# A change to a kernel

A Trainium2 kernel in Tile. Each change is traced through the code before it is run; then its result is given, and at the end why.

## The inputs

From the reference program:

~~~python
D_MODEL = 1024
BATCH = 1
SEQ = 128
DEPTH = 2
DEC_BATCH = 1
DEC_SEQ = 2048
PAST_LEN = 256
GRID_W = 64
HEAD_DIM = 64
BRANCH_W = D_MODEL // 4
POOL_WINDOWS = (2, 4, 8, 16)
POOL_GROUP_W = BRANCH_W // len(POOL_WINDOWS)
NAT_HEADS = BRANCH_W // HEAD_DIM
NAT_ROWS = 8
NAT_COLS = 16
CONV_WIDTH = 31
GQA_HEADS = BRANCH_W // HEAD_DIM
GQA_KV_HEADS = GQA_HEADS // 2
ROPE_THETA = 10000.0
Q_BLOCK = 128
LN_EPS = 1e-5
RMS_EPS = 1e-6
NEG_INF = -1e30
DEEPNORM_ALPHA = (2 * DEPTH) ** 0.25
DEEPNORM_BETA = (8 * DEPTH) ** -0.25
IN_SPLITS = (BRANCH_W, BRANCH_W,
             BRANCH_W, BRANCH_W, BRANCH_W, BRANCH_W,
             BRANCH_W, BRANCH_W, BRANCH_W,
             GQA_HEADS * HEAD_DIM, GQA_KV_HEADS * HEAD_DIM, GQA_KV_HEADS * HEAD_DIM, BRANCH_W)
IN_WIDTH = sum(IN_SPLITS)
SPLIT_POINTS = tuple(np.cumsum(IN_SPLITS)[:-1].tolist())
kernel_name = 'hybrid_diffusion_prefix_step'
~~~

The reference program's inputs, by name, type and shape:

~~~text
x_prompt: float32 [1, 128, 1024]
x_sample: float32 [1, 2048, 1024]
c: float32 [1, 1024]
cache_nat_k: float32 [1, 2, 256, 4, 64]
cache_nat_v: float32 [1, 2, 256, 4, 64]
cache_gqa_k: float32 [1, 2, 256, 2, 64]
cache_gqa_v: float32 [1, 2, 256, 2, 64]
c_ctx: float32 [1024]
w_mod: float32 [2, 1024, 3072]
b_mod: float32 [2, 3072]
w_in: float32 [2, 1024, 3072]
b_in: float32 [2, 3072]
pool_w: float32 [2, 4, 64, 64]
pool_scale: float32 [2, 256]
nat_bias: float32 [2, 4, 15, 31]
q_norm: float32 [2, 64]
k_norm: float32 [2, 64]
conv_w: float32 [2, 31, 256]
conv_b: float32 [2, 256]
conv_ln_g: float32 [2, 256]
conv_ln_b: float32 [2, 256]
conv_pw: float32 [2, 256, 256]
w_out: float32 [2, 1024, 1024]
b_out: float32 [2, 1024]
ln_g: float32 [2, 1024]
ln_b: float32 [2, 1024]
~~~

## The kernel

This version passes the check below. Parts that the changes do not touch are left out, as marked.

~~~python
from contextlib import ExitStack, contextmanager
import numpy as np
import concourse.bass as bass
import concourse.tile as tile
from concourse import mybir
F32 = mybir.dt.float32
F32R = mybir.dt.float32r
AF = mybir.ActivationFunctionType
ALU = mybir.AluOpType
AX = mybir.AxisListType
PSUM = bass.MemoryType.PSUM
DRAM = bass.MemoryType.DRAM
# ... lines 13 to 28 left out
NAT_ORDER = [1, 2, 0, 3, 4, 5, 7, 6]
# ... lines 30 to 58 left out
class Later:
# ... lines 60 to 63 left out
    def add(self, delay, fn):
        self.q.append((self.n + delay, self.seq, fn))
# ... lines 66 to 80 left out
class Lane:
    def __init__(self):
        self.gens = []
    def add(self, g, soon=False):
        if soon and self.gens:
            self.gens.insert(1, g)
        else:
            self.gens.append(g)
    def step(self):
        while self.gens:
            try:
                next(self.gens[0])
                return True
            except StopIteration:
                self.gens.pop(0)
# ... lines 96 to 99 left out
class Kern:
# ... lines 101 to 104 left out
    def pool(self, name, bufs=1, space=None, side=None):
# ... lines 106 to 110 left out
        return self.tc.tile_pool(name=name, bufs=bufs, **kw)
    def sub(self, name, group, bufs, side):
        if group not in self.groups:
            self.groups[group] = ExitStack()
        return self.groups[group].enter_context(self.pool(name, bufs, None, side))
    def close(self, group):
        self.groups.pop(group).close()
    @contextmanager
    def banks(self, *parts):
        with ExitStack() as es:
            self.psum = {n: es.enter_context(self.pool("ps" + n, b, PSUM)) for n, b in parts}
            yield
# ... lines 123 to 129 left out
    def setup(self, cst, dr):
# ... lines 131 to 178 left out
        for l in range(DEPTH):
# ... lines 180 to 184 left out
            self.lv.append(u)
# ... lines 186 to 198 left out
    def startup(self):
        nc, A, v = self.nc, self.A, self.lv[0]
        self.h0, self.u0 = {}, {}
        with self.pool("m0w", 8, side="left") as wp, self.pool("m0x", 1, side="left") as xp, self.pool(
            "m0a", 2, side="left"
        ) as ap:
# ... lines 205 to 209 left out
            for q in range(4):
                ks = slice(2 * q, 2 * q + 2)
                wm = []
                for part in range(2):
                    w = wp.tile([128, 8, 256], F32, tag="wm", name="wm")
                    nc.sync.dma_start(w, A["w_mod0"][part * 4 + q])
                    wm.append(w)
# ... lines 217 to 233 left out
                bm = [v["bm"][:, part, ks].unsqueeze(2).to_broadcast([128, 2, 2]) for part in range(2)]
# ... lines 235 to 253 left out
    def open_mod(self):
        nc = self.nc
        pool = self.sub("modc", "p1pre", 1, "right")
# ... lines 257 to 268 left out
    def mod_late(self, l, parts):
        nc, A, v = self.nc, self.A, self.lv[l]
        for part in parts:
            for n in range(8):
# ... lines 273 to 278 left out
                yield
                yield
# ... lines 281 to 284 left out
                yield
# ... lines 286 to 296 left out
    def open_p1pre(self, l):
        self.wpa = self.sub(f"p1wa{l}", "p1pre", 1, "right")
        self.ws = self.sub(f"p1ws{l}", "p1pre", 2, "right")
        self.xs = self.sub(f"p1xs{l}", "p1pre", 2, "right")
        self.hp0 = self.sub(f"p1h0{l}", "p1pre", 2, "right")
    def phase1(self, l):
        P = lambda n, g, b, side: self.sub(f"p1{n}{l}", g, b, side)
        self.rp = P("r", "p1rms", 2, "left")
        self.c1, self.b4, self.e2 = P("c", "p1", 1, "right"), P("b4", "p1", 3, "right"), P("e2", "p1", 2, "right")
        self.b1, self.b2 = P("j1", "p1", 1, "right"), P("j2", "p1", 2, "right")
        self.hp, self.wpb = P("h", "p1", 1, "right"), P("wb", "p1", 1, "right")
# ... lines 308 to 321 left out
    def prep_h(self, l, c, low=None):
# ... lines 323 to 327 left out
        for k in range(8):
            x = self.xs.tile([128, 384], F32, tag="xs", name="xs", bufs=3)
# ... lines 330 to 365 left out
    def _phase1(self, l):
# ... lines 367 to 389 left out
        def tick(ins):
            self.later.tick()
            last.append(getattr(ins, "ins", ins))
# ... lines 393 to 404 left out
        for half in range(2):
            for b, (name, _) in enumerate(BLOCKS):
                if l == 0 and half == 0 and b == 2:
                    laneD.add(self.mod_late(0, [2]))
                whi, wlo = w.pop(b)
                for ci, c in enumerate(HALVES[half]):
# ... lines 411 to 414 left out
                    elif name in ("gkv", "gq", "nv"):
                        st = None
                        for t in range(n // 128):
# ... lines 418 to 421 left out
                            st = self.evac_tok(l, name, g0 // 128 + t, t, n // 128, p, st)
                            tick(ins)
                    else:
                        for m in range(2):
                            if self.u0:
                                p, ins = self.u0.pop((c, m))
# ... lines 428 to 479 left out
    def evac_ch(self, l, name, m, g0, n, p):
# ... lines 481 to 504 left out
        else:
# ... lines 506 to 518 left out
            for hh in range(2):
                for hl, x in enumerate((eh, el)):
                    for a, b, to, r, hc in segs:
                        w = (b - a) // hc
                        dst = S[name][hl, :, m * 2 + hh, to:to + 128 * hc if hc > 1 else to + w]
                        nc.sync.dma_start(
                            f32(dst.rearrange("p (s t) -> p s t", s=hc)[:, :, :w]),
                            f32(x[hh * 64:(hh + 1) * 64, a:b].rearrange("p (s t) -> p s t", s=hc)),
                        )
            if name == "nk" and g0 == 0:
                def tr(e=e):
                    pj = self.bank("d")
                    nc.tensor.transpose(pj[:, 0:128], e[:, 0:128], self.id)
                    o = self.e2.tile([128, 128], F32, tag="nko", name="nko", bufs=1)
# ... lines 533 to 536 left out
    def quads(g0, n):
        out, a = [], 0
        if g0 == 0:
            out.append((0, NPR, 0, 1, 1))
            a = NPR
        while a < n:
            t = g0 + a - NPR
            b = min(n, a + 256 - t % 256)
            out.append((a, b, NPR + t - t % 256 + t % 256 // 2, (b - a) // GRID_W, 2))
# ... lines 546 to 555 left out
    def evac_tok(self, l, name, tg, t, nt, p, st):
        nc, S, O = self.nc, self.S, self.O
        rows = slice(tg * 128, (tg + 1) * 128)
        if name == "nv":
            e = self.e2.tile([128, 256], F32, tag="nve", name="nve", bufs=1)
# ... lines 561 to 564 left out
            return st
        nh = 4 if name == "gq" else 2
        w = nh * 64
        if t == 0:
            st = self.rp.tile([128, 3, 256], F32, tag="qb", name="qb")
        off = 0 if name == "gq" else 256
        nc.vector.tensor_tensor(st[:, t, :w], p[:, :w], self.btok[:, off:off + w], op=ALU.add)
# ... lines 572 to 581 left out
        nc.scalar.activation(sq[:, :w], st[:, t, :w], AF.Square)
# ... lines 583 to 588 left out
        if t == nt - 1:
            self.rms(l, name, tg - t, nt, nh, st, rs)
        return st
    def rms(self, l, name, t0, nt, nh, qb, rs):
# ... lines 593 to 601 left out
        nc.vector.tensor_tensor(tab, tab, g.unsqueeze(1).to_broadcast([128, k, 64]), op=ALU.mult)
# ... lines 603 to 605 left out
        def s1():
            nc.scalar.activation(rs[:, :nt, :nh], rs[:, :nt, :nh], AF.Sqrt, bias=self.eps_rms, scale=1.0 / 64)
            nc.vector.reciprocal(rs[:, :nt, :nh], rs[:, :nt, :nh])
            nc.vector.tensor_tensor(
                q4, q4, rs[:, :nt, :nh].unsqueeze(3).to_broadcast([128, nt, nh, 64]), op=ALU.mult
            )
            t1 = self.rp.tile([128, 3, 256], F32, tag="t1", name="t1", bufs=1)
            t2 = self.rp.tile([128, 3, 256], F32, tag="t2", name="t2", bufs=1)
            v = [x[:, :nt, :w].rearrange("p t (h d) -> p t h d", d=64) for x in (t1, t2)]
            for i in range(2):
                cb = rp[:, :nt, i, :].unsqueeze(2).to_broadcast([128, nt, nh, 64])
# ... lines 617 to 622 left out
        def s2(t):
            tg = t0 + t
            rows = slice(tg * 128, (tg + 1) * 128)
            if name == "gq":
                qd = self.rp.tile([128, 4, 2, 64], F32R, tag="qd", name="qd")
                nc.scalar.activation(qd, q4[:, t].unsqueeze(2).to_broadcast([128, 4, 2, 64]), AF.Copy)
# ... lines 629 to 632 left out
                if tg == 0:
                    qp = self.rp.tile([128, 4, 2, 64], F32R, tag="qd", name="qp")
                    nc.vector.tensor_copy(qp, f32(ql).unsqueeze(2).to_broadcast([128, 4, 2, 64]))
# ... lines 636 to 651 left out
    def conv_job(self, l, half, laneB):
# ... lines 653 to 658 left out
        for c in range(2):
            while c == 1 and self.cx1_done < half:
                yield
# ... lines 662 to 666 left out
            yield
# ... lines 668 to 670 left out
            for k in range(1, CW):
# ... lines 672 to 674 left out
                yield
# ... lines 676 to 678 left out
    def conv_post(self, l, job, acc):
        nc, S, v = self.nc, self.S, self.lv[l]
        prompt, a, b, sz = job
        half = int(a >= 1008)
        n = b - a
        g0 = 0 if prompt else NPR + a
# ... lines 685 to 687 left out
        st = self.b1.tile([128, 4, 6], F32, tag="cst", name="cst")
        mv = self.b1.tile([128, 4, 2], F32, tag="cmv", name="cmv")
        while self.cg_done < half:
            yield
        gt = self.b1.tile([128, 2, 256], F32, tag="jg", name="jg")
        nc.sync.dma_start(gt[:, :, :n], S["gate"][512:768, g0:g0 + n].rearrange("(c p) t -> p c t", p=128))
        for i in range(nt):
# ... lines 695 to 697 left out
            nc.vector.bn_stats(st[:sz, i, :], pj[:sz, :256])
            nc.scalar.activation(zs[:sz, i, :], pj[:sz, :256], AF.Copy)
            nc.vector.bn_aggr(mv[:sz, i, :], st[:sz, i, :])
            if i < nt - 1:
                yield
        yield
        rs = self.b1.tile([128, 4], F32, tag="crs", name="crs")
        nc.scalar.activation(rs[:sz, :nt], mv[:sz, :nt, 1], AF.Sqrt, bias=self.eps_ln[:sz])
        nc.vector.reciprocal(rs[:sz, :nt], rs[:sz, :nt])
# ... lines 707 to 710 left out
        yield
        yield
        shi = self.b1.tile([128, 2, 256], F32R, tag="jhi", name="jhi")
        slo = self.b1.tile([128, 2, 256], F32R, tag="jlo", name="jlo")
        for c in range(2):
# ... lines 716 to 726 left out
            yield
        yield
        yield
        for m in range(2):
# ... lines 731 to 736 left out
            o = self.b2.tile([128, 256], F32, tag="jo", name="jo")
            nc.vector.tensor_tensor(o[:, :n], pj[:, :n], gt[:, m, :n], op=ALU.mult)
            nc.sync.dma_start(S["mix"][512 + m * 128:512 + (m + 1) * 128, g0:g0 + n], o[:, :n])
            yield
    def pool_jobs(self, l, half):
        nc, S, v = self.nc, self.S, self.lv[l]
        def load_x(job, c):
            prompt, a, b, _ = job
# ... lines 745 to 747 left out
            nc.sync.dma_start(x[:, :n + 16], (S["ax_p"] if prompt else S["ax_l"])[cs, a:b + 16])
# ... lines 749 to 751 left out
        yield
        for i, (job, c) in enumerate(items):
            x = nxt
            prompt, a, b, _ = job
            n, seq = b - a, NPR if prompt else L
            g0 = 0 if prompt else NPR + a
# ... lines 758 to 770 left out
            yield
# ... lines 772 to 790 left out
            yield
            yield
# ... lines 793 to 796 left out
            o = self.b2.tile([128, 256], F32, tag="jo", name="jo")
# ... lines 798 to 801 left out
            yield
    def open_p2c(self, l):
        nc, A, S = self.nc, self.A, self.S
        self.pc = self.sub(f"p2c{l}", "p2", 1, "left")
# ... lines 806 to 810 left out
        for kv in range(2):
            nc.vector.memset(f32(self.qlb[kv]), 0.0)
            nc.sync.dma_start(f32(self.k1[kv][:, :L]), f32(S["k1"][kv, :, NPR:]))
            ck = self.b2.tile([128, 256], F32, tag="jo", name="ck")
            nc.sync.dma_start(ck, A["gqa_kT"][l, kv])
            ch = self.b2.tile([128, 256], F32R, tag="jo", name="ch")
# ... lines 817 to 821 left out
        q1 = pool.tile([128, 4, 256], F32R, tag="q1", name="q1")
# ... lines 823 to 826 left out
    def maxpass(self, g):
        nc, S = self.nc, self.S
        pool = self.pq if g % 2 else self.pc
        q1 = self.q1t[g]
        q2 = pool.tile([128, 4, 256], F32R, tag="q2", name="q2")
        self.q2t[g] = q2
        for t in range(2):
# ... lines 834 to 838 left out
            mx = self.pc.tile([128, 4, 5], F32, tag=f"mx{t}", name="mx")
            for h in range(4):
                for i, c0 in enumerate(range(0, NK, 512)):
# ... lines 842 to 846 left out
                    r = nc.vector.tensor_reduce(mx[:, h, i:i + 1], p[:, :n], axis=AX.X, op=ALU.max)
                    self.lastmax = getattr(r, "ins", r)
                    if h < 3 or c0 + 512 < NK:
                        yield
            nc.vector.tensor_reduce(qlb[:, :, 64:65], mx, axis=AX.X, op=ALU.max, negate=True)
            yield
            yield
# ... lines 854 to 857 left out
            yield
    def phase2(self, l):
        P = lambda n, b: self.sub(f"p2{n}{l}", "p2", b, "left")
        self.pq, self.c1, self.b2, self.b4 = P("q", 1), P("s", 1), P("b2", 2), P("b4", 5)
        self.open_p3pre(l)
        with self.tc.manual_schedule(engines={mybir.EngineType.PE}):
            self._phase2(l)
        self.close("p2")
    def _phase2(self, l):
# ... lines 867 to 880 left out
        for g in range(NG):
            q1, q2 = self.q1t.pop(g), self.q2t.pop(g)
# ... lines 883 to 888 left out
            gt = self.b2.tile([128, 2, 256], F32, tag="gt", name="gt")
# ... lines 890 to 896 left out
            zd = self.b2.tile([128, 1024], F32, tag="zd", name="zd")
# ... lines 898 to 902 left out
                        s[:, kv * 512:(kv + 1) * 512], k1[kv][:, j * 128:(j + 1) * 128],
                        q1[:, 2 * kv:2 * kv + 2, :].rearrange("p h t -> p (h t)"), start=True, stop=False,
                    )
                return s
            def scores(j, s=None):
                if s is None:
                    s = scores1(j)
                for kv in range(2):
                    o = s[:, kv * 512:(kv + 1) * 512]
                    q = q2[:, 2 * kv:2 * kv + 2, :].rearrange("p h t -> p (h t)")
                    js = slice(j * 128, (j + 1) * 128)
                    if g == 0 and j < 4:
                        nc.tensor.matmul(o, k1[kv][0:64, js], q[0:64], start=False, stop=False)
                        nc.tensor.matmul(o, self.one[64:65, :], q[64:65], start=False, stop=True)
                    else:
                        nc.tensor.matmul(o, k2[kv][0:65, js], q[0:65], start=False, stop=True)
                e = self.b4.tile([128, 1024], F32, tag="e", name="e")
                nc.scalar.activation(e, s, AF.Exp)
                pt[j] = e
            def values(j):
                e = pt[j]
                for kv in range(2):
                    nc.tensor.matmul(
                        acc[kv * 64:(kv + 1) * 64, :], vv[:, j, kv * 64:(kv + 1) * 64], e[:, kv * 512:(kv + 1) * 512],
                        start=(j == 0), stop=(j == NCH - 1),
                    )
                if j % 3 == 2:
                    if j == 2:
                        nc.vector.tensor_copy(zd, e)
                    else:
                        nc.vector.tensor_tensor(zd, zd, e, op=ALU.add)
                elif j == 1:
                    nc.gpsimd.tensor_tensor(zp, pt[0], e, op=ALU.add)
                elif j > 1:
                    nc.gpsimd.tensor_tensor(zp, zp, e, op=ALU.add)
                if j != 0:
                    pt.pop(j)
                    pt.pop(0, None)
            def step(n):
                if nxt is not None and (g or j):
                    for _ in range(n):
                        next(nxt, None)
            ahead = [scores1(0), scores1(1)] if g == 0 else [None, None]
            for j in range(0, NCH + 2, 2):
                if j < NCH:
                    scores(j, ahead[0])
                    step(1)
                    scores(j + 1, ahead[1])
                    ahead = [None, None]
                    step(2)
                later.tick()
                if j > 0:
                    values(j - 2)
                    values(j - 1)
                step(2)
            if nxt is not None:
                for _ in nxt:
                    pass
            if g == 1:
                with self.tc.issue_after(self.lastload):
                    self.load_p3pre(l)
            accs = self.b2.tile([128, 512], F32, tag="accs", name="accs")
            nc.scalar.activation(accs, acc, AF.Copy)
            def fin1(zp=zp, zd=zd, gt=gt, accs=accs, c0=c0):
                for i in range(2):
                    h = slice(i * 512, (i + 1) * 512)
                    nc.vector.tensor_tensor(zd[:, h], zd[:, h], zp[:, h], op=ALU.add)
                later.add(1, lambda: fin2(zd, gt, accs, c0))
            def fin2(zd, gt, accs, c0):
                pz = self.third()
                for kv in range(2):
                    nc.tensor.matmul(
                        pz[kv * 64:(kv + 1) * 64, :], self.ones, zd[:, kv * 512:(kv + 1) * 512], start=True, stop=True
                    )
                rz = zd[:, 0:512]
                nc.scalar.activation(rz, pz, AF.Copy)
                nc.gpsimd.tensor_tensor(accs, accs, gt.rearrange("p h t -> p (h t)"), op=ALU.mult)
                for i in range(8):
                    later.add(1 + i, lambda cs=slice(i * 64, (i + 1) * 64): recip(rz[:, cs]))
                later.add(9, lambda: fin3(rz, accs, c0))
            def recip(x):
                with self.tc.issue_after(self.lastmax):
                    nc.vector.reciprocal(x, x)
            def fin3(rz, accs, c0):
                nc.gpsimd.tensor_tensor(accs, accs, rz, op=ALU.mult)
                for kv in range(2):
                    r = 768 + kv * 128
                    nc.sync.dma_start(
                        S["mix"][r:r + 128, c0:c0 + 256].rearrange("(h d) t -> d h t", d=64),
                        accs[kv * 64:(kv + 1) * 64].rearrange("p (h t) -> p h t", h=2),
                    )
            later.add(1, fin1)
        later.flush()
    def open_p3pre(self, l):
        nc, A, S = self.nc, self.A, self.S
        c1 = self.sub(f"p3c{l}", "p3", 1, "right")
        self.pnq = self.sub(f"p3q{l}", "p3", 2, "right")
        self.b3 = self.sub(f"p3b{l}", "p3", 3, "right")
        self.nk1 = c1.tile([128, 4, L], F32R, name="nk1")
        self.ck1 = c1.tile([128, 4, PAST], F32R, name="ck1")
        self.cvt = c1.tile([128, 2, 256], F32, name="cvt")
        self.bi = c1.tile([128, 4, 2 * NLOC + PAST], F32, name="bi")
        self.nq = {}
        self.nv = [c1.tile([128, 4, 256], F32, name=f"nv{e}") for e in range(2)]
    def load_p3pre(self, l):
        nc, A, S = self.nc, self.A, self.S
        nk1, ck1, cvt = self.nk1, self.ck1, self.cvt
        for q in range(4):
            cs = slice(q * 512, (q + 1) * 512)
            for hl in range(2):
                nc.sync.dma_start(
                    f32(nk1[hl * 64:(hl + 1) * 64, :, cs]), f32(S["nk"][hl, :, :, NPR + q * 512:NPR + (q + 1) * 512])
                )
        nc.sync.dma_start(self.bi, A["nat_bi"][l])
        nc.sync.dma_start(cvt, A["cache_nat_v"][l].rearrange("(c p) d -> p c d", p=128))
        cka = self.b4.tile([128, 4, PAST], F32, tag="e", name="cka")
        nc.sync.dma_start(cka, A["nat_kT"][l])
        chh = self.b4.tile([128, 4, PAST], F32R, tag="e", name="chh")
        nc.scalar.activation(chh, cka, AF.Copy)
        nc.scalar.activation(ck1[0:64], f32(chh[0:64]), AF.Copy)
        nc.gpsimd.tensor_tensor(ck1[64:128], cka[64:128], f32(chh[64:128]), op=ALU.subtract)
        for i in NAT_ORDER[:2]:
            self.load_nq(i)
        for e in range(2):
            nc.gpsimd.memset(self.nv[e], 0.0)
            self.load_nv(NAT_ORDER[0], e)
    def load_nq(self, i):
        nc, S = self.nc, self.S
        t = [self.pnq.tile([128, 4, 256], F32R, tag=f"q{j}", name=f"nq{j}") for j in range(2)]
        c0 = NPR + i * 256
        for hl in range(2):
            for d in range(2):
                nc.sync.dma_start(f32(t[hl][d * 64:(d + 1) * 64]), f32(S["nq"][hl, :, :, c0:c0 + 256]))
        self.nq[i] = t
    def rows_of(self, i):
        return (0, 8) if i == 0 else (ROWS - 8, 8) if i == ROWS // 4 - 1 else (4 * i - 4, 11)
    def nv_first(self, i):
        return 4 - (self.rows_of(i)[1] + 1) // 3
    def load_nv(self, i, e):
        nc, S = self.nc, self.S
        k0, nr = self.rows_of(i)
        src = S["nv"][NPR:, :].rearrange("(r c) d -> r c d", c=GRID_W)
        o = self.nv_first(i)
        for rr in range(3):
            if e == 0:
                j0, j1, r0, p0 = o, 4 if rr < 2 else 3, k0 + rr, rr * KC
            else:
                j0, j1, p0 = 1 if rr == 0 else 0, 4 - o, 8 + rr * KC
                r0 = k0 + 3 * j0 + rr - 1
            nc.sync.dma_start(
                self.nv[e][p0:p0 + KC, j0:j1, :],
                src[r0:r0 + 3 * (j1 - j0) - 2:3, e * (GRID_W - KC):e * (GRID_W - KC) + KC, :].rearrange("r c d -> c r d"),
            )
    def phase3(self, l):
# ... lines 1057 to 1063 stand in the diff
        nk1, ck1, cvt, bi = self.nk1, self.ck1, self.cvt, self.bi
        NT = ROWS // 4
        st = {}
        tiles = [(i, e) for i in NAT_ORDER for e in range(2)]
        edge = [("tile", 0), ("prompt", False), ("prompt", True), ("tile", NT - 1)]
        held = {}
        gates = {}
        def load_edge():
            if edge:
                kind, i = edge.pop(0)
                if kind == "tile":
                    b = self.be1.tile([128, 4, 2 * NEDGE + PAST], F32, tag="be", name="be")
                    nc.sync.dma_start(b, A["nat_be"][l, min(i, 1)])
                else:
                    b = self.load_prompt(i)
                held[kind, i] = b
        def begin(i, e):
            x = tiles.index((i, e))
            if e == 0:
                x = x // 2
                if x + 2 < NT:
                    self.load_nq(NAT_ORDER[x + 2])
                gates[i] = self.b2.tile([128, 2, 256], F32, tag="gt", name="gt")
                c0 = NPR + i * 256
                nc.sync.dma_start(gates[i], S["gate"][256:512, c0:c0 + 256].rearrange("(c p) t -> p c t", p=128))
            d = {"bias": held["tile", i] if d_edge(i) else bi, "v": self.nv[e]}
            d["q"] = [
                t[:, :, e * 128:(e + 1) * 128] for t in self.nq[i]
            ]
            d["z"] = self.b2.tile([128, 4], F32, tag="z", name="z")
            st[i, e] = d
        def d_edge(i):
            return i in (0, NT - 1)
        def scores(i, e, h):
            d = st[i, e]
            k0, nr = self.rows_of(i)
            q = d["q"]
            s = self.bank("d", (128, 1024))
            kk = nk1[:, h, :].rearrange("p (r c) -> p r c", c=GRID_W)[:, k0:k0 + nr, e * (GRID_W - KC):e * (GRID_W - KC) + KC]
            ctx = ck1[:, h, :]
            n = nr * KC
            parts = [(512 - n, kk, n), (512, ctx, PAST)] if e == 0 else [(512 - PAST, ctx, PAST), (512, kk, n)]
            o = parts[0][0]
            for c0, r, n in parts:
                nc.tensor.matmul(s[:, c0:c0 + n], q[0][:, h], r, start=True, stop=False)
                nc.tensor.matmul(s[:, c0:c0 + n], q[1][:, h], r, start=False, stop=True)
            p = self.b3.tile([128, NLOC + PAST], F32, tag="p", name="p")
            m = self.b3.tile([128, 2], F32, tag="m", name="m")
            n = nr * KC + PAST
            b0 = e * nr * KC
            nc.vector.tensor_tensor_reduce(
                p[:, :n], s[:, o:o + n], d["bias"][:, h, b0:b0 + n], 1.0, -3.0e38, ALU.add, ALU.max, m[:, 0:1]
            )
            nc.vector.tensor_scalar(m[:, 1:2], m[:, 0:1], -1.0, None, op0=ALU.mult)
            nc.scalar.activation(p[:, :n], p[:, :n], AF.Exp, bias=m[:, 1:2], accum_out=d["z"][:, h:h + 1])
            d["p", h] = p
        def chunks(i, e):
            nr = self.rows_of(i)[1]
            v, n, o = self.nv[e], (nr + 1) // 3, self.nv_first(i)
            if e == 0:
                out = [(3 * KC * j, v, o + j) for j in range(n)]
            else:
                out = [(PAST + nr * KC - 128 - 3 * KC * (n - 1 - j), v, j) for j in range(n)]
            return out + [((1 - e) * nr * KC + x * 128, cvt, x) for x in range(2)]
        def transp(i, e, h, part):
            d = st[i, e]
            p = d["p", h]
            ch = chunks(i, e)
            if part == 0:
                d["pT", h] = self.b3.tile([128, 6, 128], F32, tag="pT", name="pT")
            pT = d["pT", h]
            a, b = (0, len(ch) - 3) if part == 0 else (len(ch) - 3, len(ch))
            t = self.third((128, 4, 128))
            for c in range(a, b):
                nc.tensor.transpose(t[:, c - a, :], p[:, ch[c][0]:ch[c][0] + 128], self.id)
            if part == 0:
                nc.vector.tensor_copy(pT[:, a:b, :], t[:, :b - a, :])
            else:
                nc.scalar.activation(pT[:, a:b, :], t[:, :b - a, :], AF.Copy)
                d.pop(("p", h))
        def values(i, e, pr):
            d = st[i, e]
            if pr == 0:
                d["acc"] = self.bank("a", (128, 4, 128))
            ch = chunks(i, e)
            for c, (_, vt, ti) in enumerate(ch):
                for hh in range(2):
                    h = pr * 2 + hh
                    nc.tensor.matmul(
# ... lines 1153 to 1163 stand in the diff
                    start=True, stop=True,
                )
            gt = gates[i]
            acc = d["acc"].rearrange("p a (r c) -> p a r c", r=4)
            for x in (1, 0):
                for c in range(2):
                    g = gt[:, c, :].rearrange("p (r s c) -> p r s c", r=4, s=2)[:, :, e, :]
                    nc.vector.tensor_tensor(g, acc[:, 2 * x + c], g, op=ALU.mult)
            if e == 1:
                c0 = NPR + i * 256
                nc.sync.dma_start(S["mix"][256:512, c0:c0 + 256].rearrange("(c p) t -> p c t", p=128), gates.pop(i))
# ... lines 1175 to 1195 stand in the diff
                if pr == 1:
                    finish(i, e)
                    x = tiles.index((i, e))
                    if x + 2 < len(tiles):
# ... lines 1200 to 1208 stand in the diff
        b = self.be1.tile([128, 3072], F32, tag="be", name="pbuf")
        q = [b[:, i * 512:(i + 1) * 512].rearrange("p (h t) -> p h t", h=4) for i in range(2)]
        nkv = 2 if gqa else 4
        v = b[:, 1536:1536 + nkv * 64]
        k = b[:, 2048:2048 + nkv * 128].rearrange("p (h t) -> p h t", h=nkv)
        if not gqa:
            for hl in range(2):
                nc.sync.dma_start(k[hl * 64:(hl + 1) * 64], f32(S["nk"][hl, :, :, :NPR]))
                for d in range(2):
                    nc.sync.dma_start(q[hl][d * 64:(d + 1) * 64], f32(S["nq"][hl, :, :, :NPR]))
            nc.sync.dma_start(v, S["nv"][:NPR, :])
            r0 = 256
        else:
            nc.sync.dma_start(q[0], f32(S["qh"][:, :, :NPR]))
            nc.sync.dma_start(q[1], f32(S["qlp"]))
            nc.sync.dma_start(k, f32(S["k1"][:, :, :NPR].rearrange("v p t -> p v t")))
            nc.sync.dma_start(v, S["gv"][:NPR, :])
            r0 = 768
        gt = self.b2.tile([128, 2, 128], F32, tag="pgt", name="pgt", bufs=1)
        nc.sync.dma_start(gt, S["gate"][r0:r0 + 256, :NPR].rearrange("(c p) t -> p c t", p=128))
# ... lines 1229 to 1235 stand in the diff
            kh = h // 2 if gqa else h
            for i in range(2):
                nc.tensor.matmul(
                    s[:, h * 128:(h + 1) * 128], q[i][:, h, :].bitcast(F32R), k[:, kh, :].bitcast(F32R),
                    start=(i == 0), stop=(i == 1),
                )
        m = self.b2.tile([128, 8], F32, tag="pm", name="pm", bufs=1)
        s4 = s[:, 0:512].rearrange("p (h t) -> p h t", h=4)
        nc.vector.tensor_reduce(m[:, 0:4], s4, axis=AX.X, op=ALU.max, negate=True)
        p = self.b3.tile([128, 4, 128], F32, tag="p", name="pp")
# ... lines 1246 to 1256 stand in the diff
        for h in range(4):
            kh = h // 2 if gqa else h
            nc.tensor.matmul(
                acc[(h % 2) * 64:(h % 2) * 64 + 64, h // 2, :], v[:, kh * 64:(kh + 1) * 64], pT[:, h, :],
                start=True, stop=True,
            )
        for c in range(2):
            nc.tensor.matmul(
                acc[:, 2 + c, :], zb[:, 2 * c:2 * c + 2, :].rearrange("p h d -> p (h d)"), self.id, start=True, stop=True
            )
        nc.vector.tensor_tensor(gt, acc[:, 2:4, :], gt, op=ALU.mult)
        nc.vector.tensor_tensor(gt, acc[:, 0:2, :], gt, op=ALU.mult)
        nc.sync.dma_start(S["mix"][r0:r0 + 256, :NPR].rearrange("(c p) t -> p c t", p=128), gt)
    def open_p4pre(self, l):
        nc, A = self.nc, self.A
        c1 = self.sub(f"p4w{l}", "p4", 1, "left")
        self.pmx = self.sub(f"p4m{l}", "p4", 2, "left")
        self.pmh = [self.sub(f"p4h{l}", "p4", 1, "left"), None]
        self.woh = c1.tile([128, 8, 1024], F32R, name="woh")
        self.wol = c1.tile([128, 8, 1024], F32R, name="wol")
    def load_p4pre(self, l):
        nc, A = self.nc, self.A
        for k in range(0, 8, 2):
            w = self.pmx.tile([128, 2, 1024], F32, tag="mx", name="wo")
            nc.sync.dma_start(w, A["w_out"][l][k * 128:(k + 2) * 128, :].rearrange("(k p) n -> p k n", p=128))
            nc.scalar.activation(self.woh[:, k:k + 2, :], w, AF.Copy)
            nc.gpsimd.tensor_tensor(self.wol[:, k:k + 2, :], w, f32(self.woh[:, k:k + 2, :]), op=ALU.subtract)
    def phase4(self, l):
        P = lambda n, b: self.sub(f"p4{n}{l}", "p4", b, "left")
        self.pmh[1], self.c1, self.b2 = P("h1", 1), P("c", 1), P("b2", 2)
        if l + 1 < self.depth:
            self.open_p1pre(l + 1)
        self._phase4(l)
        self.close("p4")
    def _phase4(self, l):
        nc, A, S, O = self.nc, self.A, self.S, self.O
        NT = T // 128
        woh, wol = self.woh, self.wol
        mt = {}
        def load_mix(p):
            m = self.pmx.tile([128, 8, 256], F32, tag="mx", name="mx")
            n = min(256, T - p * 256)
            nc.sync.dma_start(m[:, :, :n], S["mix"][:, p * 256:p * 256 + n].rearrange("(k p) t -> p k t", p=128))
            mt[p] = m
        load_mix(0)
        lng = self.c1.tile([128, 1024], F32, name="lng")
        lnb = self.c1.tile([128, 1024], F32, name="lnb")
        gates = []
        def load_gate(j):
            g = self.c1.tile([128, 1024], F32, tag="gb", name="gb")
            nc.sync.dma_start(g, S["g"][l, j:j + 1, :].to_broadcast([128, 1024]))
            bo = self.c1.tile([128, 1024], F32, tag="xo", name="bo")
            nc.sync.dma_start(bo, A["b_out_bc"][l])
            g2 = self.c1.tile([128, 1024], F32, tag="gbo", name="gbo")
            nc.gpsimd.tensor_tensor(g2, g, bo, op=ALU.mult)
            gates[:] = [g, g2]
        load_gate(0)
        nc.sync.dma_start(lng, A["ln_g_bc"][l])
        nc.sync.dma_start(lnb, A["ln_b_bc"][l])
        hl, tl = {}, {}
        def prep(t):
            m = mt[t // 2]
            ms = slice((t % 2) * 128, (t % 2) * 128 + 128)
            pool = self.pmh[t % 2]
            hi = pool.tile([128, 8, 128], F32R, tag="mhi", name="mhi")
            lo = pool.tile([128, 8, 128], F32R, tag="mlo", name="mlo")
            for k in (slice(0, 4), slice(4, 8)):
                r = nc.scalar.activation(hi[:, k], m[:, k, ms], AF.Copy)
                if t == 6:
                    self.midact = getattr(r, "ins", r)
                nc.vector.tensor_tensor(lo[:, k], m[:, k, ms], f32(hi[:, k]), op=ALU.subtract)
            hl[t] = (hi, lo)
            x = self.pmh[1].tile([128, 1024], F32, tag="x", name="x")
            src = A["x"] if l == 0 else S["x2"]
            r = nc.sync.dma_start(x, src[t * 128:(t + 1) * 128, :])
            if t == 6:
                self.midload = getattr(r, "ins", r)
            tl[t] = x
        def main(t):
            hi, lo = hl.pop(t)
            x = tl.pop(t)
            if t == 1:
                load_gate(1)
            gb, gbo = gates
            nc.vector.scalar_tensor_tensor(x, x, ALPHA, gbo, op0=ALU.mult, op1=ALU.add)
            y = self.b2.tile([128, 1024], F32, tag="y", name="y")
            st = self.b2.tile([128, 2, 6], F32, tag="st", name="st")
            tail = t == NT - 1
            ps = None if tail else self.bank("d", (128, 1024))
            def evac(o, ns):
                nc.vector.tensor_tensor(y[:, ns], o, gb[:, ns], op=ALU.mult)
                nc.vector.tensor_tensor(y[:, ns], y[:, ns], x[:, ns], op=ALU.add)
            for n in range(2):
                ns = slice(n * 512, (n + 1) * 512)
                o = self.bank("s") if tail else ps[:, ns]
                for k in range(8):
                    nc.tensor.matmul(o, hi[:, k, :], woh[:, k, ns], start=(k == 0), stop=False)
                    nc.tensor.matmul(o, hi[:, k, :], wol[:, k, ns], start=False, stop=False)
                    nc.tensor.matmul(o, lo[:, k, :], woh[:, k, ns], start=False, stop=(k == 7))
                if tail:
                    evac(o, ns)
                    nc.vector.bn_stats(st[:, n, :], y[:, ns])
            if not tail:
                evac(ps, slice(0, 1024))
                for n in range(2):
                    nc.vector.bn_stats(st[:, n, :], y[:, n * 512:(n + 1) * 512])
            mv = self.b2.tile([128, 4], F32, tag="mv", name="mv")
            nc.vector.bn_aggr(mv[:, 0:2], st.rearrange("p a b -> p (a b)"))
            nc.scalar.activation(mv[:, 2:3], mv[:, 1:2], AF.Sqrt, bias=self.eps_ln)
            nc.vector.reciprocal(mv[:, 2:3], mv[:, 2:3])
# ... lines 1367 to 1377 left out
        def trans(t):
            y = tl.pop(("y", t))
# ... lines 1380 to 1401 left out
    def run(self, depth=DEPTH, stop=9):
        tc, self.depth = self.tc, depth
        with ExitStack() as es:
            dr = es.enter_context(tc.tile_pool(name="dram", bufs=1, space=DRAM))
            cst = es.enter_context(self.pool("cst", side="left"))
# ... lines 1407 to 1537 left out
~~~

## The check

Each version is built for the chip and then run in the instruction-level simulator with its race detector on. The run must end, and the outputs must be finite and agree with the reference within bounds. A version can fail by a data race, a semaphore race, a deadlock, NaN or inf, wrong values, a read of memory that it has not written, or a refusal by the build. The simulator fills memory that was never written with NaN and refuses most reads of bytes that still belong to an earlier tile. Tile gives a tile its slot at its first write; tiles of one tag take their slots in the order in which the code first writes them, while other ready work may be reordered; a deadlock over slots is found when the kernel is built. The race detector takes semaphore waits and drains, with what follows from them, as order. Queue order serves between TensorE's matmuls and transposes, except in the row-tile case below; on another engine it does not order a compute instruction's write after an earlier compute instruction's read, whatever the distance. It also counts as data races, when nothing orders them, two engines on one PSUM bank and 32-partition quadrant, reads included; two matmuls from different row tiles of one tiling mode into one bank and quadrant; and two Pool instructions in which different Q7 cores both read or both write the same 16 partitions, the cores being counted from each operand's start partition. A wait on an engine's compute instruction covers its earlier compute instructions. Most reads of SBUF or PSUM bytes last written under another tensor's name are refused, padding included.

## Change 1, to the kernel above

~~~diff
--- before.py
+++ after.py
@@ -1057,7 +1057,8 @@
         P = lambda n, b: self.sub(f"p3{n}{l}", "p3", b, "right")
         self.open_p4pre(l)
         self.b2, self.be1 = P("b2", 2), P("be", 1)
-        self._phase3(l)
+        with self.tc.manual_schedule(engines={mybir.EngineType.PE}):
+            self._phase3(l)
         self.close("p3")
     def _phase3(self, l):
         nc, A, S = self.nc, self.A, self.S
@@ -1153,11 +1154,14 @@
                         d["acc"][hh * 64:(hh + 1) * 64, pr, :], vt[:, ti, h * 64:(h + 1) * 64], d["pT", h][:, c, :],
                         start=(c == 0), stop=(c == len(ch) - 1),
                     )
+        def inverse(i, e):
+            d = st[i, e]
+            zb = d["zb"] = self.b2.tile([128, 4, 64], F32, tag="zb", name="zb", bufs=1)
+            nc.vector.reciprocal(d["z"], d["z"])
+            nc.vector.tensor_copy(zb, d["z"].unsqueeze(2).to_broadcast([128, 4, 64]))
         def finish(i, e):
             d = st.pop((i, e))
-            zb = self.b2.tile([128, 4, 64], F32, tag="zb", name="zb", bufs=1)
-            nc.vector.reciprocal(d["z"], d["z"])
-            nc.vector.tensor_copy(zb, d["z"].unsqueeze(2).to_broadcast([128, 4, 64]))
+            zb = d["zb"]
             for c in range(2):
                 nc.tensor.matmul(
                     d["acc"][:, 2 + c, :], zb[:, 2 * c:2 * c + 2, :].rearrange("p h d -> p (h d)"), self.id,
@@ -1175,21 +1179,23 @@
         pairs = [(i, e, pr) for i, e in tiles for pr in range(2)]
         n = len(pairs)
         load_edge()
+        prompt = None
         for s in range(n + 2):
-            if s < n:
-                i, e, pr = pairs[s]
-                if pr == 0:
-                    begin(i, e)
-                scores(i, e, 2 * pr)
-                scores(i, e, 2 * pr + 1)
-                if pr == 1 and e == 1 and d_edge(i):
-                    held.pop(("tile", i))
-                    load_edge()
-            if 0 <= s - 1 < n:
-                i, e, pr = pairs[s - 1]
-                for hh in range(2):
+            for hh in range(2):
+                if s < n:
+                    i, e, pr = pairs[s]
+                    if (pr, hh) == (0, 0):
+                        begin(i, e)
+                    scores(i, e, 2 * pr + hh)
+                    if (pr, e, hh) == (1, 1, 1) and d_edge(i):
+                        held.pop(("tile", i))
+                        load_edge()
+                if 0 <= s - 1 < n:
+                    i, e, pr = pairs[s - 1]
                     transp(i, e, 2 * pr + hh, 0)
                     transp(i, e, 2 * pr + hh, 1)
+                    if (pr, hh) == (1, 1):
+                        inverse(i, e)
             if 0 <= s - 2 < n:
                 i, e, pr = pairs[s - 2]
                 values(i, e, pr)
@@ -1200,9 +1206,11 @@
                         self.load_nv(*tiles[x + 2])
             if s == 8:
                 self.load_p4pre(l)
-            if s in (15, 20):
-                gqa = s == 20
-                self.prompt_attn(l, gqa, *held.pop(("prompt", gqa)))
+            if s in (15, 21):
+                gqa = s == 21
+                prompt = self.prompt_attn(l, gqa, *held.pop(("prompt", gqa)))
+            if prompt and next(prompt, 0) == 0:
+                prompt = None
                 load_edge()
     def load_prompt(self, gqa):
         nc, S = self.nc, self.S
@@ -1229,7 +1237,6 @@
         return q, k, v, gt
     def prompt_attn(self, l, gqa, q, k, v, gt):
         nc, S = self.nc, self.S
-        zb = self.b2.tile([128, 4, 64], F32, tag="zb", name="pzb", bufs=1)
         r0 = 768 if gqa else 256
         s = self.bank("d", (128, 1024))
         for h in range(4):
@@ -1246,11 +1253,14 @@
         z = m[:, 4:8]
         for h in range(4):
             nc.scalar.activation(p[:, h, :], s4[:, h, :], AF.Exp, bias=m[:, h:h + 1], accum_out=z[:, h:h + 1])
+        yield 1
         t = self.third((128, 4, 128))
         for h in range(4):
             nc.tensor.transpose(t[:, h, :], p[:, h, :], self.id)
         pT = self.b3.tile([128, 4, 128], F32, tag="pT", name="ppT")
         nc.vector.tensor_copy(pT, t)
+        yield 1
+        zb = self.b2.tile([128, 4, 64], F32, tag="zb", name="pzb", bufs=1)
         nc.vector.reciprocal(z, z)
         nc.vector.tensor_copy(zb, z.unsqueeze(2).to_broadcast([128, 4, 64]))
         acc = self.third((128, 4, 128))
~~~

### Trace

1. Hunks, in order.
 - `phase3`: `_phase3` now runs under `manual_schedule(engines={PE})`, so the TensorE order is the code order.
 - `inverse`: the `zb` tile (pool b2, tag "zb", bufs=1), its reciprocal and its broadcast copy move out of `finish`; `finish` reads `d["zb"]`.
 - Main loop: scores and transp alternate per head; `inverse` follows the last transp of a tile. This touches tags "p" and "pT" (pool b3), bank "d" and `third`.
 - Prompt: starts at s = 15 and 21 instead of 15 and 20; it is now a generator advanced once per s; `load_edge` runs when it ends.
 - `prompt_attn`: two yields; `pzb` is allocated after the second.

2. Trip counts. L = 2048 and GRID_W = 64 give 32 rows, NT = 8, 16 tiles, n = 32, s = 0..33. `NAT_ORDER` has 8 entries, which agrees.

3. Generator protocol. `next(prompt, 0) == 0` is false on `yield 1` and true at exhaustion. For a start at 15: s=15 gives scores and exps, s=16 the transposes and the copy to `ppT`, s=17 `pzb`, values and the store, then `prompt = None` and `load_edge()`. The second runs at s = 21, 22, 23. They never overlap.

4. Is the edge buffer held in time? "be" has one slot.
 - The initial call loads tile 0, used by pairs 8..11 (index 2 of `NAT_ORDER`) and popped at s=11. That loads prompt False, popped at 15.
 - The end at s=17 loads prompt True, popped at 21. The end at s=23 loads tile 7.
 - Tile 7 has index 6, pairs 24..27; `begin` at s=24 reads `held["tile", 7]`. One step of margin, so there is no KeyError, and every new "be" write follows the last reader of the old one in code.

5. Is "zb" a slot cycle? Tile x calls `inverse` at s = 2x+2 and `finish` at s = 2x+3. `pzb` is written at s = 17 and 23, after `finish` of x = 7 and x = 10 in the same s; the next `inverse` is at 18 and 24. The PE reader of each holder precedes anything that needs the next one. `d["z"]` is complete, since all four exps precede `inverse` in code, and Tile adds the waits. This closes; a start at 20 would have failed here.

6. Tag "p", 3 slots. In a normal s, two are live from pair s-1. `scores(h0)` takes the third, transp h0 frees one, `scores(h1)` takes it.
 At the end of s=15 `pp` is the third live. At s=16 the VectorE write of p(16,h0) must wait for p(15,h0), freed by transp(15,h0). On PE the only work before that transp is the matmul for scores(16,h0), which needs a "d" slot and not a "p" slot. PE goes on, and the slot comes free. p(16,h1) likewise waits for transp(15,h1). Two "d" tiles may be held; no cycle appears if "d" has two slots.

7. Tag "pT", also 3 slots: `self.b3 = self.sub(f"p3b{l}", "p3", 3, "right")`. A pT tile is freed by the PE matmuls of `values`, and in each s `values(s-2)` stands after all transp of pair s-1.
 Normal s: two are live (pair s-2) and pT(s-1,h0) takes the third. pT(s-1,h1) must wait for `values(s-2)`. Its two transposes go into two `third` tiles whose evacuation is blocked. PE needs two `third` tiles before it reaches `values`; with two it gets there and the wait resolves.

8. Now with the prompt. At s=16, `values(14)` frees pair 14's tiles; pT(15,h0) and pT(15,h1) stay live. Then the second piece of the prompt runs `pT = self.b3.tile(..., tag="pT", name="ppT")`. All three slots are taken: 15h0, 15h1, ppT. ppT is read only after the second yield, at the end of s=17.

9. s=17 in PE order: scores(17,h0); transp(16,h0) part 0 and part 1; scores(17,h1); transp(16,h1) part 0 and part 1; `values(15)`; `finish`; the last piece of the prompt. pT(16,h0) has no slot until `values(15)` frees one. So neither `nc.vector.tensor_copy(pT[:, a:b, :], t[...])` nor the ScalarE copy of part 1 can run. Each part takes its own `t = self.third((128, 4, 128))`, one 2 KiB bank. Four such tiles are occupied before PE reaches `values(15)`, and none can be evacuated.

10. Are there four? The body of `third` and the bank split of this phase are in left-out lines. What is printed: PSUM has 8 banks per partition, as the Trainium skill states on its PSUM page. A "d" tile of (128, 1024) fp32 fills two banks. Two-slot use of such tiles shows in phase 2, `ahead = [scores1(0), scores1(1)]`; the shape is seen in `s[:, kv * 512:(kv + 1) * 512]`. With two "d" slots (4 banks) and at least one bank for `acc` ("a"), at most 3 remain. The fourth transpose group, or the third if `third` has two slots, then waits for a `third` slot. That slot waits for a copy, the copy for a pT slot, the pT slot for `values(15)`, and `values(15)` for its turn on PE behind the waiting transpose.

11. Could something else free a pT slot? ppT is freed by the prompt's values matmuls, later still on PE. A copy may be reordered on VectorE or ScalarE, but it still lacks a destination. Before the change the scheduler could bring `values(15)` ahead of the transposes; under `manual_schedule` it cannot. The old loop had the same excess and depended on that freedom. The same state arises at s=23.

12. Remaining places. `finish` writes `acc[:, 2+c]` from `zb` through the same full-width matmul as before. Operands and engines are unchanged, so there is no new legality or space question. The stored values are the same, in a different order. `load_nv` stays after the values that read the old `nv`, and `load_p4pre` stays at s=8.

13. Weighing. Edge loads, "zb" and "p" close. The prompt's ppT, now held across a yield beside two live pT tiles, forces four unevacuated PSUM tiles under a fixed PE order. Only an unseen bank split with four `third` slots would save it, and the printed use of "d" argues against that. The cycle is one over slots, which the build would find while scheduling. Forecast: deadlock, first at s=17 of phase 3.

Verdict before the run: it deadlocks (chance of passing: 30 in 100).

### Result

The version deadlocked.

~~~text
DeadlockException: Deadlock detected!
Tile pgt_12111 (needed by I-12112, InstDMACopy from kernel.py::1236) is waiting for a slot of tag 'pgt' (without tag= or offset=, a tile's tag is its name) of pool 'p3b20' (bufs=1); all of that tag's slots are held by pgt_11661.
Tile pbuf_12106 (needed by I-12107, InstDMACopy from kernel.py::1230) is waiting for a slot of tag 'be' of pool 'p3be0' (bufs=1); all of that tag's slots are held by pbuf_11653.
Tile gt_12241 (needed by I-12242, InstDMACopy from kernel.py::1089) is waiting for a slot of tag 'gt' (without tag= or offset=, a tile's tag is its name) of pool 'p3b20' (bufs=2); all of that tag's slots are held by gt_11698, gt_11961.
Tile nq0_11955 (needed by I-11957, InstDMACopy from kernel.py::1035) is waiting for a slot of tag 'q0' of pool 'p3q0' (bufs=2); all of that tag's slots are held by nq0_11423, nq0_11692.
Tile nq1_11956 (needed by I-11959, InstDMACopy from kernel.py::1035) is waiting for a slot of tag 'q1' of pool 'p3q0' (bufs=2); all of that tag's slots are held by nq1_11424, nq1_11693.
Tile pzb_12093 (needed by I-12095, InstTensorCopy from kernel.py::1265) is waiting for a slot of tag 'zb' of pool 'p3b20' (bufs=1); all of that tag's slots are held by zb_12006.
Tile pT_12039 (needed by I-12049, InstActivation from kernel.py::1143) is waiting for a slot of tag 'pT' (without tag= or offset=, a tile's tag is its name) of pool 'p3b0' (bufs=3); all of that tag's slots are held by pT_11974, pT_11995, ppT_12027.
Tile ps_z_12066 (needed by I-12067, InstMatmult from kernel.py::1139) is waiting for a slot of tag 'z' of pool 'psz' (bufs=1); all of that tag's slots are held by ps_z_12040.
If the tiles on a line above must be live at the same time, raise bufs= for their tag or give some of them another tag.
  line 1536, in kernel: with tile.TileContext(nc, schedule_with_timeline_sim=True) as tc:
~~~

## Trying a fix

Steps 8 to 11 found it: `pT_12039` waits behind `pT_11974`, `pT_11995`, `ppT_12027`, and TensorE stalls on `ps_z_12066` behind `ps_z_12040`. The yield after the `ppT` copy set it off. `ppT` must be written and read in one step; waiting earlier needs no added SBUF.

~~~diff
--- before.py
+++ after.py
@@ -1255,4 +1255,5 @@
             nc.scalar.activation(p[:, h, :], s4[:, h, :], AF.Exp, bias=m[:, h:h + 1], accum_out=z[:, h:h + 1])
         yield 1
+        yield 1
         t = self.third((128, 4, 128))
         for h in range(4):
@@ -1260,5 +1261,4 @@
         pT = self.b3.tile([128, 4, 128], F32, tag="pT", name="ppT")
         nc.vector.tensor_copy(pT, t)
-        yield 1
         zb = self.b2.tile([128, 4, 64], F32, tag="zb", name="pzb", bufs=1)
         nc.vector.reciprocal(z, z)
~~~

At s=17 and s=23 `ppT` now comes after `values(s-2)`, and its own matmuls free it before the next transposes. `pzb` still follows `finish`. The new risk is `pp`, held one step longer in tag "p"; `transp` of each head frees a slot without needing the new score tile, so that closes. Slot totals and step counts stay. An unseen bank rotation or a hidden second fault is the remaining doubt. Chance of passing: 86 in 100.

The patched version passed the check.

The run confirms that the deadlock is gone with `ppT` written and read in one piece; the patched version was not run on a chip. It cures the fault for the check. It gives up the step between the `ppT` copy and the matmuls that read it. "`ppT` must be written and read in one step" is too strong: more slots for tag "pT", or `values` before the transposes, are other places to mend.

## Why change 1 failed

The deciding rule is the check's: tiles of one tag are first written in code order, and under `manual_schedule` TensorE keeps code order too, so a matmul that frees a slot cannot pass a transpose that waits for one. In the earlier passing kernel `prompt_attn` ran whole in one s, so in code order `ppT` was consumed before the next transposes, and TensorE order was not fixed.

On a chip. The build stops while the instructions are being ordered, so no program exists and nothing reaches a chip.

The trace in hindsight. The forecast was right, by the true cause; steps 8 and 9 decided it. Step 11 is false in "The old loop had the same excess": the old loop ran the prompt whole, so in code order `ppT` was read for the last time before the next transposes. Its excess was one tile (four against three), where the new one reaches five. What it says of the old scheduler's freedom was not run. Step 10 rested on left-out lines for the bank split; its "at most 3 remain" fits the ids, by which the fourth transpose group is likely the one that blocks. Step 5 holds: the wait on "zb" is a consequence, and the patched version passes with `pzb` still in that tag.

To carry over. When a tile is held across a yield and TensorE order is fixed, count the live tiles of its tag at the next trip, then count how many unevacuated PSUM tiles TensorE must pass before it reaches the matmul that frees a slot.
